# A change to a kernel

A Trainium2 kernel in raw Bass. Each change is traced through the code before it is run; then its result is given, and at the end why.

## The inputs

From the reference program:

~~~python
D_MODEL = 1024
BATCH = 1
SEQ = 256
DEPTH = 1
DEC_BATCH = 1
DEC_SEQ = 1024
PAST_LEN = 128
SSD_D_INNER = 1024
SSD_HEAD_DIM = 64
SSD_N_HEADS = SSD_D_INNER // SSD_HEAD_DIM
SSD_N_GROUPS = 2
SSD_D_STATE = 64
SSD_CONV = 5
SSD_CHUNK = 128
SSD_CONV_DIM = SSD_D_INNER + 2 * SSD_N_GROUPS * SSD_D_STATE
ATTN_HEADS = 8
ATTN_HEAD_DIM = 64
ATTN_V_DIM = 2 * ATTN_HEAD_DIM
ATTN_QK_WIDTH = ATTN_HEADS * 2 * ATTN_HEAD_DIM
ATTN_V_WIDTH = ATTN_HEADS * ATTN_V_DIM
Q_BLOCK = 128
REL_BUCKETS = 32
REL_MAX_DIST = 128
PEER_N_KEYS = 128
PEER_N_EXPERTS = PEER_N_KEYS * PEER_N_KEYS
PEER_HEADS = 8
PEER_D_KEY = 128
PEER_TOPK = 16
PEER_TOKEN_BLOCK = 128
IN_WIDTH = SSD_D_INNER + SSD_CONV_DIM + 2 * SSD_N_HEADS + 2 * ATTN_QK_WIDTH + ATTN_V_WIDTH + 2 * D_MODEL
EPS = 1e-6
kernel_name = "hybrid_ssd_diffattn_peer_encoder"
~~~

The reference program's inputs, by name, type and shape:

~~~text
x_prompt: float32 [1, 256, 1024]
x_sample: float32 [1, 1024, 1024]
rel_bias: float32 [32, 8]
norm1_gain: float32 [1, 1024]
w_in: float32 [1, 1024, 7456]
conv_w: float32 [1, 5, 1, 1280]
conv_b: float32 [1, 1280]
dt_bias_f: float32 [1, 16]
dt_bias_b: float32 [1, 16]
a_log_f: float32 [1, 16]
a_log_b: float32 [1, 16]
d_skip: float32 [1, 16]
ssd_norm_gain: float32 [1, 1024]
w_ssd_proj: float32 [1, 1024, 1024]
q_norm_gain: float32 [1, 64]
k_norm_gain: float32 [1, 64]
lambda_q1: float32 [1, 64]
lambda_k1: float32 [1, 64]
lambda_q2: float32 [1, 64]
lambda_k2: float32 [1, 64]
subln_gain: float32 [1, 128]
w_attn_proj: float32 [1, 1024, 1024]
w_out: float32 [1, 1024, 1024]
norm2_gain: float32 [1, 1024]
peer_w_q: float32 [1, 1024, 1024]
peer_sub_keys: float32 [1, 2, 128, 64]
peer_u: float32 [1, 16384, 1024]
peer_v: float32 [1, 16384, 1024]
~~~

## The kernel

This version passes the check below. Parts that the changes do not touch are left out, as marked.

~~~python
import math
from contextlib import ExitStack
import concourse.bass as bass
from concourse import mybir
F32 = mybir.dt.float32
U32 = mybir.dt.uint32
ALU = mybir.AluOpType
ACT = mybir.ActivationFunctionType
AX = mybir.AxisListType
P = 128
D = 1024
DC = D // P
# ... lines 13 to 18 left out
SSD_HEADS, SSD_HD, STATE = 16, 64, 64
# ... lines 20 to 24 left out
KEYS, TOPK, PHEADS = 128, 16, 8
# ... lines 26 to 29 left out
DB = TD // P
# ... lines 31 to 38 left out
        ins.then_inc(self.sem, 1)
        self.n += 1
    def settle(self):
        self.eng.wait_ge(self.sem, self.n)
    def link(self, ins):
        self.step(ins)
        self.settle()
class Consts:
    def __init__(self, nc):
        self.nc, self.own = nc, []
    def semaphore(self, name):
        self.own.append(self.nc.alloc_semaphore(name=name))
        return self.own[-1]
    def software_semaphore(self, name):
        return self.nc.alloc_semaphore(name=name)
    def end_stage(self):
        self.nc.clear_and_free_semaphores(self.own)
        self.nc.all_engine_barrier()
        self.own = []
def constants(nc, ctx):
    c = Consts(nc)
    c.ident = ctx.enter_context(nc.sbuf_tensor("ident", [P, P], F32))
    c.ones = ctx.enter_context(nc.sbuf_tensor("ones", [P, P], F32))
    c.exchange = ctx.enter_context(nc.sbuf_tensor("exchange", [P, P], F32))
    filled = ctx.enter_context(nc.semaphore("c_filled"))
    shaped = ctx.enter_context(nc.semaphore("c_shaped"))
    with nc.Block() as block:
        @block.gpsimd
        def _(pool):
            pool.memset(c.ones[:], 1.0).then_inc(filled, 1)
            pool.wait_ge(filled, 1)
            pool.affine_select(out=c.ident[:], in_=c.ones[:], compare_op=ALU.is_equal, fill=0.0, base=0,
                               pattern=[[-1, P]], channel_multiplier=1).then_inc(shaped, 1)
            pool.affine_select(out=c.exchange[:], in_=c.ones[:], compare_op=ALU.is_equal, fill=0.0, base=1 - P,
# ... lines 73 to 78 stand in the diff
        sem = c.semaphore
        FR = mybir.dt.float32r
        PASSES = ((0, 0), (0, 1), (1, 0))
        opening = sb("opening", [P, 2 * (PADW + CONVW)])
        x_in = [opening[:, b * D:(b + 1) * D] for b in range(2)]
        x_nrm = [opening[:, (2 + b) * D:(3 + b) * D] for b in range(2)]
        pad = [opening[:, b * PADW:(b + 1) * PADW] for b in range(2)]
        conv = [opening[:, 2 * PADW + b * CONVW:2 * PADW + (b + 1) * CONVW] for b in range(2)]
        cw, cb = sb("cw", [P, CONV_TILES, CONV]), sb("cb", [P, CONV_TILES])
        g1 = sb("g1", [P, DC])
        ms, rt = sb("ms", [P, 2]), sb("rt", [P, 2])
        xt = [opening[:, 4 * D + q * 512:4 * D + (q + 1) * 512].rearrange("p (a b) -> p a b", a=4) for q in range(2)]
        xn = [sb(f"xn{j}", [P, DC, T], FR) for j in range(2)]
        VD = D + 2 * SSD_HEADS
        VN = VD // 3
        raw = [sb(f"w_raw{b}", [P, VD]) for b in range(2)]
        w = [[sb(f"w_tile{b}{j}", [P, DC, P], FR) for j in range(2)] for b in range(2)]
        wv = [sb(f"wv{j}", [P, DC, VD], FR) for j in range(2)]
        out = [sb(f"proj_out{b}", [P, T]) for b in range(2)]
        x_sq = out[0][:, 0:D]
        turned = [ctx.enter_context(nc.psum_tensor(f"turned{b}", [P, 4, P], F32)) for b in range(2)]
        acc = [ctx.enter_context(nc.psum_tensor(f"proj_acc{b}", [P, 3, 512], F32)) for b in range(2)]
        g1_in = sem("p_g1_in")
        x_loaded = [sem(f"p_x_loaded{b}") for b in range(2)]
        sq_done, rt_done, rc_done = sem("p_sq_done"), sem("p_rt_done"), sem("p_rc_done")
        ms_done, x_scaled, x_turned = sem("p_ms_done"), sem("p_x_scaled"), sem("p_x_turned")
        xt_done, x_hi = sem("p_xt_done"), sem("p_x_hi")
        x_lo = [sem(f"p_x_lo{q}") for q in range(2)]
        raw_in = [sem(f"p_raw_in{b}") for b in range(2)]
        w_hi, w_lo = sem("p_w_hi"), sem("p_w_lo")
        tile_done = [sem(f"p_tile_done{b}") for b in range(2)]
        evacuated = [sem(f"p_evacuated{b}") for b in range(2)]
        stored = [c.software_semaphore(f"p_stored{b}") for b in range(2)]
        conv_in, halo_done = sem("p_conv_in"), sem("p_halo_done")
        conv_step, conv_done, silu_done = sem("p_conv_step"), sem("p_conv_done"), sem("p_silu_done")
        HALF = PROJ_TILES // 2
# ... lines 115 to 117 left out
        accf = [a.rearrange("p a b -> p (a b)") for a in acc]
# ... lines 119 to 132 left out
        with nc.Block() as block:
            @block.sync
            def _(sp):
# ... lines 136 to 160 left out
                sp.dma_start(v32[:], vec32.unsqueeze(0).broadcast_to([P, 2, 32])).then_inc(v32_in, 16)
# ... lines 162 to 169 left out
            def _(act):
# ... lines 171 to 257 left out
                for j in range(VB):
                    act.wait_ge(tile_done[0], V0 + j + 1)
                    act.wait_ge(stored[0], (V0 + j) * 16)
                    nc.scalar.activation(dt_raw[:, 2 * j, :], acc[0][:, 2, step_cols], ACT.Copy)
                    nc.scalar.activation(thirds(out[0]), acc[0][:, :, 0:VN], ACT.Copy).then_inc(evacuated[0], 1)
# ... lines 263 to 276 left out
            def _(dve):
                dve.wait_ge(g1_in, 16)
                def scale_turned(n):
                    for q in range(2):
# ... lines 281 to 283 left out
                        nc.vector.tensor_tensor(xt[q][:], turned[q][:], g1[:, 4 * q:4 * q + 4].unsqueeze(2).broadcast_to([P, 4, P]),
# ... lines 285 to 332 left out
                for j in range(VB):
                    dve.wait_ge(tile_done[1], V0 + j + 1)
                    dve.wait_ge(stored[1], (V0 + j) * 16)
                    nc.vector.tensor_copy(dt_raw[:, 2 * j + 1, :], acc[1][:, 2, step_cols])
                    nc.vector.tensor_copy(thirds(out[1]), acc[1][:, :, 0:VN]).then_inc(evacuated[1], 1)
# ... lines 338 to 342 left out
                dc.link(nc.vector.tensor_tensor(tf[0], dt_raw[:], v32[:, 0:1, :].broadcast_to([P, TB, 32]), ALU.add))
# ... lines 344 to 355 left out
                dc.link(nc.vector.tensor_tensor(a_dt[:], dt[:], acol[:].unsqueeze(1).broadcast_to([P, TB, 32]), ALU.mult))
# ... lines 357 to 360 left out
            def _(pe):
                def tile_part(s, b, half):
# ... lines 363 to 368 left out
                    for k in range(half * HV, (half + 1) * HV):
                        for i, (p, q) in enumerate(PASSES):
                            last = nc.tensor.matmul(acc[b][:, s, 0:tn], w[b][p][:, k, :], xn[q][:, k, t0:t0 + tn],
# ... lines 372 to 375 left out
                for n in range(TB):
# ... lines 377 to 379 left out
                    for q in range(2):
                        if n:
                            pe.wait_ge(xt_done, 2 * n + q - 1)
                        for j in range(4):
                            last = nc.tensor.transpose(turned[q][:, j, :], x_nrm[n % 2][:, (4 * q + j) * P:(4 * q + j + 1) * P], c.ident[:])
# ... lines 385 to 387 left out
                def tile(b):
                    for k in range(DC):
                        for i, (p, q) in enumerate(PASSES):
                            for s, (t0, tn) in enumerate(SPANS):
                                last = nc.tensor.matmul(acc[b][:, s, 0:tn], w[b][p][:, k, :], xn[q][:, k, t0:t0 + tn],
# ... lines 393 to 402 left out
                for tb in range(TB):
                    b = tb % 2
                    pe.wait_ge(evacuated[b], V0 + tb // 2)
                    for k in range(DC):
                        for i, (p, q) in enumerate(PASSES):
                            x_part = xn[p][:, k, tb * P:(tb + 1) * P]
                            st = dict(start=(k == 0 and i == 0), stop=(k == DC - 1 and i == 2))
                            for s in range(3):
                                last = nc.tensor.matmul(acc[b][:, s, 0:VN], x_part, wv[q][:, k, s * VN:(s + 1) * VN], **st)
# ... lines 412 to 470 left out
def ssd(nc, c, feat, dt_steps, d_col, gain, yn_feat, rpart):
    QUADS, C4 = 4, 4 * SSD_HD
# ... lines 473 to 489 left out
    with ExitStack() as ctx:
        sb = lambda n, s, d=F32: ctx.enter_context(nc.sbuf_tensor(n, s, d))
        ps = lambda n, s: ctx.enter_context(nc.psum_tensor(n, s, F32))
# ... lines 493 to 513 left out
        x_tok = [sb(f"x_tok{b}", [P, TB, C4]) for b in range(2)]
        xw = [[sb(f"xw{j}{d}", [P, C4]) for d in range(2)] for j in range(2)]
        after, before, zero = (t[:, 0:P] for t in (xw[0][0], xw[0][1], xw[1][0]))
        neg_f = [t[:, P:2 * P] for t in (xw[0][0], xw[0][1])]
        pick_f = xw[1][0][:, P:P + 2 * TB]
        prev = [sb(f"prev{b}", [P, TB, C4]) for b in range(2)]
        scan_t = sb("scan_t", [P, C4])
# ... lines 521 to 525 left out
        seg = ps("seg", [P, 4, 512])
        turn_bank = [ps(f"turn_bank{b}", [P, 512]) for b in range(2)]
        py = [ps(f"py{b}", [P, 512]) for b in range(2)]
# ... lines 529 to 534 left out
        qk_sums = py[0][0:ROWS, :]
        root, rinv = (e_all[0:ROWS, j].rearrange("p a b -> p (a b)") for j in range(2))
        state_bank = [t[:, 0:C4] for t in turn_bank], turn_bank[1][:, 0:C4]
        first = [seg[:, j, :] for j in range(4)] + [t[:] for t in turn_bank]
        ring = [seg[:, j, :] for j in range(3)]
        plain = seg[:, 3, :]
        place = {ch: i for i, ch in enumerate(TURN_ORDER)}
        norm_bank = [turn_bank[0][:], turn_bank[1][:], plain[:, 0:256]], [seg[:, 0, :], seg[:, 1, :], seg[:, 2, 0:256]]
# ... lines 543 to 564 left out
        with nc.Block() as block:
# ... lines 566 to 603 left out
            def _(pool):
# ... lines 605 to 609 left out
                sel(upto, c.ones, ALU.is_ge, 0.0, 1, -1)
                sel(since, c.ones, ALU.is_ge, 0.0, -1, 1)
                sel(after, c.ones, ALU.is_gt, 0.0, -1, 1)
                sel(before, c.ones, ALU.is_gt, 0.0, 1, -1)
# ... lines 614 to 623 left out
                nc.gpsimd.tensor_copy(ident_r[:], c.ident[:])
                for d in range(2):
                    nc.gpsimd.tensor_copy(pick_both[:, :, 64 * d:64 * d + 64],
                                          pick_f[:, TB * d:TB * d + TB].unsqueeze(2).broadcast_to([P, TB, 64]))
# ... lines 628 to 638 left out
                def weigh(q, k):
# ... lines 640 to 642 left out
                    for d, ch in enumerate(steps[k]):
                        ins = nc.gpsimd.tensor_tensor(
                            xw[k % 2][d].rearrange("p (h e) -> p h e", h=4), x_tok[q % 2][:, place[ch], :].rearrange("p (h e) -> p h e", h=4),
                            wst[:, d, ch, 4 * q:4 * q + 4].unsqueeze(2).broadcast_to([P, 4, 64]), ALU.mult)
# ... lines 647 to 649 left out
                def skip_of(q):
                    if q >= 2:
                        pool.wait_ge(y_done, (q - 1) * TB)
                    for j in range(2):
                        ins = nc.gpsimd.tensor_scalar(skip[q % 2][j][:], c.ident[:], dcol[:, 2 * q + j:2 * q + j + 1], None, ALU.mult)
# ... lines 655 to 670 left out
            def _(act):
                def keep_turned(q, u):
                    act.wait_ge(x_turned, q * UNITS + u + 1)
                    bank = turn_bank[u % 2] if q == 0 else turn_bank[0]
                    nc.scalar.activation(x_tok[q % 2][:, 2 * u:2 * u + 2, :].rearrange("p a b -> p (a b)"), bank[:],
# ... lines 676 to 685 left out
                for k in range(2 * TB):
                    act.wait_ge(pe_a, TB + 6 + k + 1)
                    nc.scalar.activation(cbT[:, k // TB, k % TB, :], py[k % 2][:, 0:P], ACT.Copy).then_inc(act_a, 1)
# ... lines 689 to 702 left out
                nc.scalar.activation(rows[:], seg[:], ACT.Copy).then_inc(row_hi, 1)
                def keep_y(n):
                    q, ch = divmod(n, TB)
                    act.wait_ge(y_done, n + 1)
                    nc.scalar.activation(y_all[:, 2 * q:2 * q + 2, ch * P:(ch + 1) * P],
                                         py[n % 2][:, 0:2 * P].rearrange("p (a b) -> p a b", a=2), ACT.Copy).then_inc(y_read, 1)
# ... lines 709 to 739 left out
                for k in (6, 7):
                    square_y(k)
                root_of(0)
                for j in range(4, 8):
                    square_qk(j)
                root_of(1)
                for j in range(8, 16):
                    square_qk(j)
                act.wait_ge(qk_root_in, 1)
                nc.scalar.activation(root, root, ACT.Sqrt).then_inc(qk_root, 1)
                act.wait_ge(qk_rinv, 1)
                nc.scalar.activation(rpart[0][0:ROWS, :], rinv, ACT.Copy).then_inc(qk_hi, 1)
            @block.tensor
            def _(pe):
                def turn_x(q, u):
                    if q == 0 and u >= 2:
                        pe.wait_ge(x_tok_done, u - 1)
                    if q:
                        pe.wait_ge(x_tok_done, q * UNITS + u)
                    bank = turn_bank[u % 2] if q == 0 else turn_bank[0]
                    for i, ch in enumerate(TURN_ORDER[2 * u:2 * u + 2]):
                        for j in range(2):
                            last = nc.tensor.transpose(bank[:, (2 * i + j) * P:(2 * i + j + 1) * P],
                                                       xT[q % 3][j][:, ch * P:(ch + 1) * P], c.ident[:])
                    last.then_inc(x_turned, 1)
                def states(q, k):
                    g = q // 2
                    pe.wait_ge(xw_done, q * NS + k + 1)
                    if q:
                        pe.wait_ge(scanned, q * NS + k)
                    elif k >= 2:
                        pe.wait_ge(scanned, k - 1)
                    bank = state_bank[1] if q else state_bank[0][k % 2]
                    for d, ch in enumerate(steps[k]):
# ... lines 774 to 779 stand in the diff
                pe.wait_ge(bc_in, 32)
                for ch in range(TB):
                    if ch >= 2:
                        pe.wait_ge(dve_a, ch - 1)
                    nc.tensor.transpose(py[ch % 2][:, 0:P], bT[:, ch * P:(ch + 1) * P], c.ident[:]).then_inc(pe_a, 1)
                pe.wait_ge(masks, 2)
                pe.wait_ge(dve_a, TB)
                pe.wait_ge(steps_in, 16)
                pe.wait_ge(x_tok_done, UNITS)
                for bank, m, d in zip(first, (upto, since, after, before, c.ones, c.ones), (0, 1, 0, 1, 0, 1)):
                    nc.tensor.matmul(bank[:, 0:160], m[:],
                                     a[:, :, 16 * d:16 * d + 16], start=True, stop=True).then_inc(pe_a, 1)
                for k in range(2 * TB):
                    g, ch = k // TB, k % TB
                    half = slice(64 * g, 64 * g + 64)
                    if k >= 2:
                        pe.wait_ge(act_a, 1 + k - 1)
                    nc.tensor.matmul(py[k % 2][:, 0:P], bT[half, ch * P:(ch + 1) * P], cT[half, ch * P:(ch + 1) * P],
                                     start=True, stop=True).then_inc(pe_a, 1)
                    if k == 1:
                        pe.wait_ge(cs_spread, 1)
                        pe.wait_ge(dve_a, TB + 2)
                        pe.wait_ge(act_a, 1)
                    if 1 <= k <= 16:
                        head = k - 1
                        last = nc.tensor.transpose(seg[:, head // 4, head % 4 * P:(head % 4 + 1) * P], cs_set[:, head, :], c.ident[:])
                        if head == 15:
# ... lines 807 to 812 stand in the diff
                    q, ch = divmod(n, TB)
                    if n:
                        pe.wait_ge(ecs_done, n)
                    nc.tensor.matmul(plain, pick_both[:, ch, :], rows[:, q, :], start=True, stop=True).then_inc(cs_done, 1)
                    for d in range(2):
                        at = 2 * n + d
                        if at >= 3:
                            pe.wait_ge(exp_done, at - 2)
                        one = pick_r[:, d * TB + ch:d * TB + ch + 1]
                        nc.tensor.matmul(ring[at % 3], one.broadcast_to([P, P]), rows[:, q, :], start=True, stop=False)
                        nc.tensor.matmul(ring[at % 3].rearrange("p (a b) -> p a b", a=4), ident_r[:],
                                         neg[d][:].unsqueeze(1).broadcast_to([P, 4, P]), start=False, stop=True).then_inc(masked, 1)
                def outputs(n):
                    q, ch = divmod(n, TB)
                    if ch == 0:
                        pe.wait_ge(scanned, (q + 1) * NS)
                    pe.wait_ge(m_done, n + 1)
                    pe.wait_ge(ce_done, n + 1)
                    if n >= 2:
                        pe.wait_ge(y_read, n - 1)
                    pe.wait_ge(skip_done, q + 1)
                    for h in range(4):
                        if h % 2 == 0:
                            j = h // 2
                            nc.tensor.matmul(py[n % 2][:, j * P:(j + 1) * P], skip[q % 2][j][:], xT[q % 3][j][:, ch * P:(ch + 1) * P],
                                             start=True, stop=False)
                        o = py[n % 2][64 * (h % 2):64 * (h % 2) + 64, (h // 2) * P:(h // 2 + 1) * P]
                        nc.tensor.matmul(o, x_tok[q % 2][:, place[ch], h * 64:(h + 1) * 64], e[n % EB][0][:, h, :], start=False, stop=False)
                        last = nc.tensor.matmul(o, prev[q % 2][:, ch, h * 64:(h + 1) * 64], ecs[n % EB][:, h, :], start=False, stop=True)
                    last.then_inc(y_done, 1)
                pe.wait_ge(masks, 6)
                pe.wait_ge(row_lo, 1)
                for n in range(2):
                    cumulate(n)
                for n in range(2, LAST + 3):
# ... lines 848 to 861 left out
                    if LAST - 4 <= n < LAST:
                        k = n - LAST + 4
                        pe.wait_ge(sq_done, k + 1)
                        for s, (t0, tn) in enumerate(SPANS[0:2]):
                            nc.tensor.matmul(norm_bank[0][s], c.ones[:], y_sq[k][:, t0:t0 + tn], start=(k == 0), stop=(k == 3))
                    if n == LAST:
                        pe.wait_ge(ecs_done, LAST)
                        t0, tn = SPANS[2]
                        for k in range(4):
                            last = nc.tensor.matmul(norm_bank[0][2], c.ones[:], y_sq[k][:, t0:t0 + tn], start=(k == 0), stop=(k == 3))
# ... lines 872 to 884 left out
                for k in range(4, 8):
                    pe.wait_ge(sq_done, k + 1)
                    for s, (t0, tn) in enumerate(SPANS):
                        last = nc.tensor.matmul(norm_bank[1][s], c.ones[:], y_sq[k][:, t0:t0 + tn], start=(k == 4), stop=(k == 7))
# ... lines 889 to 892 left out
            def _(dve):
# ... lines 894 to 896 left out
                for ch in range(TB):
                    dve.wait_ge(pe_a, ch + 1)
                    nc.vector.tensor_copy(b_tok[:, ch, :], py[ch % 2][:, 0:P]).then_inc(dve_a, 1)
# ... lines 900 to 919 left out
                def decay(q, k):
                    if q * NS + k:
                        dve.wait_ge(scanned, q * NS + k)
                    for d, ch in enumerate(steps[k]):
                        r = slice(64 * d, 64 * d + 64)
                        ins = nc.vector.tensor_tensor(h4(scan_t[r, :]), h4(prev[q % 2][r, ch, :]),
                                                      dec[r, ch, 4 * q:4 * q + 4].unsqueeze(2).broadcast_to([64, 4, 64]), ALU.mult)
                    dq.step(ins)
                def advance(q, k):
# ... lines 929 to 932 left out
                    bank = state_bank[1] if q else state_bank[0][k % 2]
                    for d, ch in enumerate((steps[k][0] + 1, steps[k][1] - 1)):
                        r = slice(64 * d, 64 * d + 64)
                        ins = nc.vector.tensor_tensor(prev[q % 2][r, ch, :], scan_t[r, :], bank[r, :], ALU.add)
                    ins.then_inc(scanned, 1)
                def matrix(n):
                    q, ch = divmod(n, TB)
                    dve.wait_ge(ecs_done, n + 1)
                    nc.vector.tensor_tensor(ecs[n % EB][:], ecs[n % EB][:],
                                            cdup[:, q // 2:q // 2 + 1, ch * P:(ch + 1) * P].broadcast_to([P, 4, P]),
# ... lines 943 to 946 left out
                    nc.vector.tensor_tensor(m, m, cbT[:, q // 2:q // 2 + 1, ch, :].broadcast_to([P, 4, P]),
# ... lines 948 to 959 left out
                nc.vector.tensor_tensor(rows[64:P], seg[64:P], rows[64:P].bitcast(F32), ALU.subtract).then_inc(row_lo, 1)
# ... lines 961 to 1004 left out
def attention(nc, c, feat, v_tok, rel_bias, bucket_hot, q_gain, k_gain, lam_vecs, sub_gain, rpart, o_feat):
    LEFT = SAMPLE - P
    STRIP = LEFT + SAMPLE
    RT = 2 * SAMPLE
# ... lines 1009 to 1024 left out
    HALF = n_uses // 2
# ... lines 1026 to 1029 left out
    with ExitStack() as ctx:
        sb = lambda n, s, d=F32: ctx.enter_context(nc.sbuf_tensor(n, s, d))
        ps = lambda n, s: ctx.enter_context(nc.psum_tensor(n, s, F32))
# ... lines 1033 to 1060 left out
        sc = ps("sc", [P, 4, 512])
        tr = [ps(f"tr{b}", [P, 4, P]) for b in range(2)]
        po = [ps(f"po{b}", [P, 512]) for b in range(2)]
        PO = (0, 0, 1)
        scf = sc.rearrange("p a b -> p (a b)")
# ... lines 1066 to 1085 left out
        with nc.Block() as block:
            @block.sync
            def _(sp):
                for dst, src in ((rel[:], rel_bias), (hot, bucket_hot)):
                    sp.dma_start(dst, src).then_inc(tab_in, 16)
                def load_small():
                    for dst, src in ((qg[:], q_gain), (kg[:], k_gain), (sg_[:], sub_gain)):
                        sp.dma_start(dst, src).then_inc(small_in, 16)
                    sp.dma_start(lamv[:], lam_vecs.unsqueeze(0).broadcast_to([P, 4, HD])).then_inc(small_in, 16)
# ... lines 1095 to 1163 left out
            def _(act):
# ... lines 1165 to 1176 left out
                def keep_output(g, h):
                    q0, qn = groups[g][0], groups[g][1]
                    act.wait_ge(pv_done[g], h + 1)
                    nc.scalar.activation(o_all[:, bass.ds(h, 1), q0:q0 + qn].rearrange("p a t -> p (a t)"),
                                         po[PO[g]][:, 0:qn], ACT.Copy).then_inc(po_read[PO[g]], 1)
# ... lines 1182 to 1192 left out
                        elif not first:
                            turn_copy(NB - LAG + n, h - 1)
                        act.wait_ge(nmx_done, h * NB + n + 1)
                        for m in range(2):
                            nc.scalar.activation(e[b][m][:, 0:keys], e[b][m][:, 0:keys], ACT.Exp, bias=nmx[b][:, m:m + 1],
                                                 accum_out=sm[b][:, m:m + 1]).then_inc(exp_done, 1)
                        if n:
                            scale_rest(n - 1, h)
                        elif not first:
                            scale_rest(NB - 1, h - 1)
                        if n == 2 and not first:
                            keep_output(1, h - 1)
                        if n == 6:
                            keep_output(0, h)
                        if n == 7 and not first:
                            keep_output(2, h - 1)
                head(0, first=True)
                with act.Fori(1, HEADS) as h:
                    head(h)
                scale_rest(NB - 1, HEADS - 1)
                for n in range(NB - LAG, NB):
                    turn_copy(n, HEADS - 1)
                for g in (1, 2):
                    keep_output(g, HEADS - 1)
                for h in range(HEADS):
                    if h >= 2:
                        act.wait_ge(osum, h - 1)
                    if h == 0:
                        act.wait_ge(po_read[0], 2 * HEADS)
                        act.wait_ge(po_read[1], HEADS)
                    nc.scalar.activation(raw[h % 2][:], o_all[:, h, :], ACT.Square).then_inc(osq, 1)
                act.wait_ge(root_in, 1)
                nc.scalar.activation(root[:], root[:], ACT.Sqrt).then_inc(root_done, 1)
                act.wait_ge(rinv_done, 1)
# ... lines 1227 to 1236 stand in the diff
                    if not isinstance(h, int) or h:
                        for m in range(2):
                            pe.wait_ge(sc_read[m], NB * h)
                    for r in range(6):
                        t0, tn = SPANS[r % 3]
                        if r >= 4:
                            pe.wait_ge(spread_read, 6 * h + r - 3)
                        for j in range(2):
                            rows = slice(32 * (r % 3), 32 * (r % 3) + 32)
                            last = nc.tensor.matmul(sc[:, r % 4, 0:tn], pick_st[rows, r // 3, :], rpart[j][rows, 0:tn],
                                                    start=(j == 0), stop=(j == 1))
                        last.then_inc(spread, 1)
                def scores(n, h):
                    q0, k0, keys = blocks[n][:3]
                    kn = min(512, keys)
                    for s in range(0, keys, 512):
                        for m in range(2):
                            rows = slice(64 * m, 64 * m + 64)
                            if s == 0 and n:
                                pe.wait_ge(sc_read[m], NB * h + n)
                            last = nc.tensor.matmul(sc[:, 2 * m + s // 512, 0:kn], nq[rows, q0:q0 + P],
                                                    nk[rows, k0 + s:k0 + s + kn], start=True, stop=True)
                            if s + kn == keys:
                                last.then_inc(sc_done[m], 1)
                def turn(n, h):
                    pe.wait_ge(w_done, NB * h + n + 1)
                    for u, k, nk in uses[n]:
                        if u >= 2 or not isinstance(h, int) or h:
                            pe.wait_ge(tr_read[u % 2], HALF * h + u // 2)
                        for j in range(nk):
                            last = nc.tensor.transpose(tr[u % 2][:, j, :], e[n % EB][0][:, (k + j) * P:(k + j + 1) * P], c.exchange[:])
                        last.then_inc(tr_done[u % 2], 1)
                    pe.nop().then_inc(w_turned, 1)
                def values(g, h, part=0, parts=1):
                    _, qn, k0, keys = groups[g]
                    q = 1 if g else 0
                    chunks = keys // P
                    if part == 0:
                        pe.wait_ge(v_in[q], 16 * (h + 1))
                        if g or not isinstance(h, int) or h:
                            pe.wait_ge(po_read[PO[g]], (2 * h, 2 * h + 1, h)[g])
                        ends = [u for n in range(last_of[g] + 1) for u, _, _ in uses[n]]
                        for b in range(2):
                            pe.wait_ge(tr_read[b], HALF * h + len([u for u in ends if u % 2 == b]))
                    for k in range(part * chunks // parts, (part + 1) * chunks // parts):
                        last = nc.tensor.matmul(po[PO[g]][:, 0:qn], vh[q][:, k, :], wT[g][:, k, :],
                                                start=(k == 0), stop=(k == chunks - 1))
                    if part == parts - 1:
                        last.then_inc(pv_done[g], 1)
                def head(h, first=False, more=True):
# ... lines 1287 to 1292 stand in the diff
                            turn(NB - LAG + n, h - 1)
                        if n < 2 and not first:
                            values(1, h - 1, 2 + n, 4)
                        if 3 <= n < 7 and not first:
                            values(2, h - 1, n - 3, 4)
                        if n == 5:
                            values(0, h)
                    values(1, h, 0, 4)
                    if more:
                        spread_norms(h + 1)
                    turn(NB - LAG, h)
                    values(1, h, 1, 4)
                spread_norms(0)
                head(0, first=True)
                with pe.Fori(1, HEADS - 1) as h:
                    head(h)
                head(HEADS - 1, more=False)
                for n in range(NB - LAG + 1, NB):
                    turn(n, HEADS - 1)
                    values(1, HEADS - 1, n - NB + LAG + 1, 4)
                values(2, HEADS - 1)
                pe.wait_ge(sc_read[1], NB * HEADS)
                pe.wait_ge(tr_read[0], HALF * HEADS)
                pe.wait_ge(pool_c, 9)
                for h in range(HEADS):
                    pe.wait_ge(osq, h + 1)
                    for s, (t0, tn) in enumerate(SPANS):
                        at = ROWS - 1 - 32 * s - h
# ... lines 1321 to 1326 stand in the diff
                    if r >= 4:
                        pe.wait_ge(spread_read, 6 * HEADS + r - 3)
                    for j in range(2):
                        rows = slice(32 * (r % 3), 32 * (r % 3) + 32)
                        last = nc.tensor.matmul(sc[:, r % 4, 0:tn], pick_or[rows, r // 3, :], rpart[j][rows, 0:tn],
                                                start=(j == 0), stop=(j == 1))
                    last.then_inc(spread, 1)
            @block.vector
            def _(dve):
                dve.wait_ge(small_in, 64)
                lam = Chain(dve, lam_step)
                lam.link(nc.vector.tensor_tensor(lamp[:], lamv[:, 0:4:2, :], lamv[:, 1:4:2, :], ALU.mult))
                lam.link(nc.vector.tensor_reduce(lams[:], lamp[:], AX.X, ALU.add))
                dve.wait_ge(exp_lam, 1)
                lam.link(nc.vector.tensor_tensor(nlam[:], lams[:, 1:2], lams[:, 0:1], ALU.subtract))
                lam.link(nc.vector.tensor_scalar(nlam[:], nlam[:], LAM_INIT, None, ALU.subtract))
                lam.link(nc.vector.tensor_scalar(qg[:], qg[:], HD ** -0.5, None, ALU.mult))
                lam.link(nc.vector.tensor_scalar(sg_[:], sg_[:], 1.0 - LAM_INIT, None, ALU.mult))
                def rest_of_rinv(n):
                    dve.wait_ge(rinv_hi, n)
                    nc.vector.tensor_tensor(rpart[1][0:ROWS, :], rinv[0:ROWS, :], rpart[0][0:ROWS, :].bitcast(F32), ALU.subtract).then_inc(rinv_lo, 1)
                def normalise(h):
                    by_block = lambda t: t.rearrange("p (n q) -> p n q", q=P)
                    dve.wait_ge(k_in, 32 * (h + 1))
                    if not isinstance(h, int) or h:
                        for m in range(2):
                            dve.wait_ge(sc_done[m], NB * h)
                    for r in range(6):
                        t0, tn = SPANS[r % 3]
                        dve.wait_ge(spread, 6 * h + r + 1)
                        dst = by_block(nq[:, t0:t0 + tn])[:, :, ::-1] if r < 3 else by_block(nk[:, t0:t0 + tn])
                        nc.vector.scalar_tensor_tensor(
                            out=dst, in0=by_block(raw[r // 3][:, t0:t0 + tn]), scalar=(qg, kg)[r // 3][:, 0:1],
                            in1=by_block(sc[:, r % 4, 0:tn]), op0=ALU.mult, op1=ALU.mult).then_inc(spread_read, 1)
# ... lines 1361 to 1414 left out
                for r in range(3 * HEADS):
                    h, (t0, tn) = r // 3, SPANS[r % 3]
                    dve.wait_ge(spread, 6 * HEADS + r + 1)
                    ins = nc.vector.scalar_tensor_tensor(out=o_all[:, h, t0:t0 + tn], in0=o_all[:, h, t0:t0 + tn],
                                                         scalar=sg_[:, 0:1], in1=sc[:, r % 4, 0:tn],
# ... lines 1420 to 1424 left out
def mix(nc, c, feat, yn_feat, o_feat, w_ssd, w_attn, w_out, wo, mixed):
# ... lines 1426 to 1428 left out
    with ExitStack() as ctx:
# ... lines 1430 to 1436 left out
        acc = [ctx.enter_context(nc.psum_tensor(f"mx_acc{b}", [P, 3, 512], F32)) for b in range(2)]
        accf = [t.rearrange("p a b -> p (a b)") for t in acc]
# ... lines 1439 to 1448 left out
        with nc.Block() as block:
# ... lines 1450 to 1501 left out
                        act.wait_ge(first_in[k], 16)
                    else:
                        act.wait_ge(piece_in[k % 2], 16 * ((k - DC) // 2 + 1))
                        act.wait_ge(src_used, k - DC + 1)
                    nc.scalar.activation(src[0][:, k % DC, :], landed(k), ACT.Copy).then_inc(src_hi, 1)
                def part_hi(n):
                    act.wait_ge(raw_in[n % 2], 16 * (n // 2 + 1))
                    if n >= 2:
                        act.wait_ge(tile_done, n - 1)
                    nc.scalar.activation(whole(w[n % 2][0]), raw[n % 2][:], ACT.Copy).then_inc(w_hi, 1)
                part_hi(0)
                for k in range(DC):
                    piece_hi(k)
                for n in range(NT - 1):
                    part_hi(n + 1)
                    if n == DC - 1:
                        for k in range(DC, NT):
                            piece_hi(k)
            @block.tensor
            def _(pe):
                def tile(n, b, by_piece=None, last_use=False):
                    pe.wait_ge(w_lo, n + 1)
                    if not isinstance(n, int) or n >= 2:
                        pe.wait_ge(gated, n - 1)
                    for k in range(DC):
                        if by_piece is not None:
                            pe.wait_ge(src_lo, by_piece + k + 1)
                        for i, (p, q) in enumerate(PASSES):
                            for s, (t0, tn) in enumerate(SPANS):
                                last = nc.tensor.matmul(acc[b][:, s, 0:tn], w[b][p][:, k, :], src[q][:, k, t0:t0 + tn],
                                                        start=(k == 0 and i == 0), stop=(k == DC - 1 and i == 2))
                        if last_use and k < DC - 1:
                            last.then_inc(src_used, 1)
                    last.then_inc(tile_done, 1)
# ... lines 1536 to 1541 stand in the diff
                        for b in range(2):
                            tile(2 * i + (base + 1 + b), 1 - b)
                    tile(base + DC - 1, 1, last_use=(base == 0))
            @block.vector
            def _(dve):
                def piece_lo(k):
                    dve.wait_ge(src_hi, k + 1)
                    nc.vector.tensor_tensor(src[1][:, k % DC, :], landed(k), src[0][:, k % DC, :].bitcast(F32),
                                            ALU.subtract).then_inc(src_lo, 1)
                for k in range(DC):
                    piece_lo(k)
                for n in range(NT):
                    if n == DC - 1:
                        for k in range(DC, NT):
                            piece_lo(k)
                    dve.wait_ge(tile_done, n + 1)
                    dve.wait_ge(gate_in[n % 2], 16 * (n // 2 + 1))
                    g = gate[n % 2][:]
                    if n < DC:
                        nc.vector.tensor_tensor(mixed[:, n, :], accf[n % 2][:, 0:T], g, ALU.mult).then_inc(gated, 1)
                    else:
                        nc.vector.tensor_tensor(g, accf[n % 2][:, 0:T], g, ALU.mult).then_inc(gated, 1)
                        dve.wait_ge(gated, n + 1)
                        nc.vector.tensor_tensor(mixed[:, n - DC, :], mixed[:, n - DC, :], g, ALU.add).then_inc(mixed_done, 1)
                dve.wait_ge(mixed_done, DC)
def route(nc, c, x, wo, gain2, xn, w_q, keys, h_tok, hn_tok, routed, xn2_feat, expert_tok, gate_tok):
    SLOTS = PHEADS * TOPK
    RUNS = ((0, 1, 0, 16), (1, 3, 16, 8), (4, 4, 40, 4), (8, 8, 56, 1))
    CANDS = 64
    assert all((a0 + 1) * (bn + 1) > TOPK for a0, _, _, bn in RUNS) and TOPK == 16
    with ExitStack() as ctx:
        sb = lambda n, s, d=F32: ctx.enter_context(nc.sbuf_tensor(n, s, d))
        ps = lambda n, s: ctx.enter_context(nc.psum_tensor(n, s, F32))
        sem = c.semaphore
        wq = sb("r_wq", [P, DC, D])
# ... lines 1577 to 1605 left out
        acc = ps("r_acc", [P, 2, 512])
# ... lines 1607 to 1618 left out
        with nc.Block() as block:
# ... lines 1620 to 1650 left out
            def _(pool):
# ... lines 1652 to 1658 left out
                for n in range(TB - 1):
                    pool.wait_ge(marked[1], n + 1)
                    for j, rows in ((0, slice(0, 8)), (1, slice(8, 16))):
                        pool.wait_ge(marked[j], n + 1)
                        h4 = hit[j].rearrange("p (h s) r -> p h s r", h=PHEADS)
                        nc.gpsimd.tensor_tensor(h4, h4, topf[:, rows, :].unsqueeze(2).broadcast_to([P, PHEADS, TOPK, TOPK]),
# ... lines 1665 to 1740 left out
            def _(pe):
                def add_up(n):
                    if n:
                        pe.wait_ge(h_done, n)
                    for k in range(DC):
                        for h in range(2):
                            last = nc.tensor.matmul(acc[:, h, :], xn[:, k, n * P:(n + 1) * P], wo[:, k, h * 512:(h + 1) * 512],
                                                    start=(k == 0), stop=(k == DC - 1))
                    last.then_inc(h_sum, 1)
                def turn_rows(n, q):
# ... lines 1751 to 1756 left out
                    for j in range(4):
                        last = nc.tensor.transpose(turn_ps[:, j, :], hn[n % 2][:, (4 * q + j) * P:(4 * q + j + 1) * P], c.ident[:])
# ... lines 1759 to 1780 left out
                def turn(n):
# ... lines 1782 to 1786 left out
                    for j, t in enumerate((pick[0][:], pick[1][:], gates[n % 2].rearrange("p h s -> p (h s)"))):
                        last = nc.tensor.transpose(turn_ps[:, j, :], t, c.ident[:])
# ... lines 1789 to 1818 left out
            def _(dve):
                dve.wait_ge(rank_done, 1)
                PER = 12
                def sum_rows(n):
# ... lines 1823 to 1825 left out
                    nc.vector.tensor_tensor(xb[b][:], acc.rearrange("p a b -> p (a b)"), xb[b][:], ALU.add).then_inc(h_done, 1)
# ... lines 1827 to 1832 left out
                def finish(n):
# ... lines 1834 to 1839 left out
                    if n < GB:
                        nc.vector.tensor_tensor(gate_tok[:, n, :].rearrange("p (h s) -> p h s", h=PHEADS), gate[:],
                                                gsum[:].unsqueeze(2).broadcast_to([P, PHEADS, TOPK]), ALU.mult)
                    nc.vector.tensor_tensor(gate[:], gate[:], gsum[:].unsqueeze(2).broadcast_to([P, PHEADS, TOPK]),
                                            ALU.mult).then_inc(gate_done, 1)
                def block_of(n, more):
# ... lines 1846 to 1889 left out
                    for a0, an, at, bn in RUNS:
                        nc.vector.tensor_tensor(cand[:, :, at:at + an * bn].rearrange("p h (a b) -> p h a b", a=an),
                                                top[:, 0:8, a0:a0 + an].unsqueeze(3).broadcast_to([P, PHEADS, an, bn]),
                                                top[:, 8:16, 0:bn].unsqueeze(2).broadcast_to([P, PHEADS, an, bn]), ALU.add)
# ... lines 1894 to 1913 left out
                    nc.vector.tensor_tensor(gate[:], best[:], best[:, :, 0:1].broadcast_to([P, PHEADS, TOPK]),
                                            ALU.subtract).then_inc(shift_done, 1)
                    settle()
                    nc.vector.tensor_tensor(hit[0][:], begins[:].unsqueeze(1).broadcast_to([P, SLOTS, TOPK]),
                                            posf[0][:].unsqueeze(2).broadcast_to([P, SLOTS, TOPK]), ALU.is_le).then_inc(marked[0], 1)
# ... lines 1919 to 1927 left out
                    nc.vector.tensor_tensor(hit[1][:], rank[:].unsqueeze(1).broadcast_to([P, SLOTS, TOPK]),
                                            posf[1][:].unsqueeze(2).broadcast_to([P, SLOTS, TOPK]), ALU.is_equal).then_inc(marked[1], 1)
# ... lines 1930 to 1933 left out
                def fold_last(j):
# ... lines 1935 to 1937 left out
                    nc.vector.tensor_tensor(h4, h4, topf[:, rows, :].unsqueeze(2).broadcast_to([P, PHEADS, TOPK, TOPK]),
# ... lines 1939 to 1955 left out
def spread_gates(nc, c, routed, routed_stored, gates):
    GRP = 4
    RING = 4
# ... lines 1959 to 1965 left out
    with ExitStack() as ctx:
# ... lines 1967 to 1973 left out
        first = [sb(f"g_first{b}", [P, GRP, KEYS]) for b in range(RING)]
        second = [sb(f"g_second{b}", [P, GRP, KEYS]) for b in range(RING)]
        out = [sb(f"g_out{b}", [P, KEYS, P]) for b in range(2)]
        acc = [ctx.enter_context(nc.psum_tensor(f"g_acc{b}", [P, GRP, KEYS], F32)) for b in range(RING)]
# ... lines 1978 to 1987 left out
        with nc.Block() as block:
# ... lines 1989 to 2035 left out
            def _(dve):
# ... lines 2037 to 2039 left out
                def marks(i):
                    for h in range(STAGES):
                        n = STAGES * i + h
                        dve.wait_ge(staged, n + 1)
                        for p in range(RING):
                            dve.wait_ge(summed[p], n)
                            nc.vector.tensor_tensor(first[p][:], key_ps[:].unsqueeze(1).broadcast_to([P, GRP, KEYS]),
                                                    now[h][:, 0, p * GRP:(p + 1) * GRP].unsqueeze(2).broadcast_to([P, GRP, KEYS]), ALU.is_equal)
# ... lines 2048 to 2055 left out
            def _(pe):
                with pe.Fori(0, DB * ROUNDS) as n:
                    for p in range(RING):
# ... lines 2059 to 2063 left out
                        for j in range(GRP):
                            last = nc.tensor.matmul(acc[p][:, j, :], first[p][:, j, :], second[p][:, j, :], start=True, stop=True)
                        last.then_inc(summed[p], 1)
            @block.scalar
            def _(act):
# ... lines 2069 to 2081 left out
                def keep(n, b, j, g):
# ... lines 2083 to 2085 left out
                    nc.scalar.activation(dst, acc[p].rearrange("a t b -> a b t"), ACT.Copy).then_inc(kept[p], 1)
# ... lines 2087 to 2111 left out
def experts(nc, c, xs, xn2_feat, h_tok, hn_tok, gates, gates_stored, gain2_row, expert_tok, gate_tok, u_exp, v_exp, u_rows, y):
# ... lines 2113 to 2117 left out
    HALF = D // 2
    HELD = 4
    ORING = 4
    OT, RT = 2 * DB, 2 * (DB - 1)
# ... lines 2122 to 2127 left out
    bank = lambda t, odd: (RT * odd + ring(t)) % ORING
    assert 2 * RT % ORING == 0 and RB % GB == 0 and TURN % 2 == 0
    with ExitStack() as ctx:
        sb = lambda n, s, d=F32: ctx.enter_context(nc.sbuf_tensor(n, s, d))
        ps = lambda n, s: ctx.enter_context(nc.psum_tensor(n, s, F32))
# ... lines 2133 to 2144 left out
        acc = sb("e_acc", [P, DB, D])
        ph = [ps(f"e_ph{b}", [P, 512]) for b in range(2)]
        held = ps("e_held", [P, D])
        po = [ps(f"e_po{q}", [P, HALF]) for q in range(ORING)]
# ... lines 2149 to 2164 left out
        with nc.Block() as block:
            @block.sync
            def _(sp):
# ... lines 2168 to 2179 left out
                sp.dma_start(row[0][:], gain2_row.broadcast_to([P, D])).then_inc(gain_in, 16)
# ... lines 2181 to 2186 left out
                for s, (lo, n) in enumerate(((0, NEAR // 2), (NEAR // 2, DB - NEAR // 2))):
                    sp.dma_start(acc[:, lo:lo + n, :], h_tok[GT + lo * P:GT + (lo + n) * P, :].rearrange("(c p) n -> p c n", p=P)).then_inc(h_in[s], 16)
# ... lines 2189 to 2217 left out
                for n in range(DB):
# ... lines 2219 to 2222 left out
                    sp.dma_start(y[GT + n * P:GT + (n + 1) * P, :], acc[:, n, :]).then_inc(y_out, 16)
# ... lines 2224 to 2290 left out
            def _(pe):
# ... lines 2292 to 2302 left out
                def second_product(p, t, odd, first, last):
# ... lines 2304 to 2311 left out
                    else:
                        out = po[bank(t, odd)][:]
# ... lines 2314 to 2353 left out
            def _(dve):
# ... lines 2355 to 2382 left out
                def add_output(p, t, odd, first=False):
# ... lines 2384 to 2387 left out
                    a = acc[:, t // 2, t % 2 * HALF:(t % 2 + 1) * HALF]
                    dve.wait_ge(o_done, OT * p + t + 1)
                    nc.vector.tensor_tensor(a, a, po[bank(t, odd)][:], ALU.add).then_inc(o_added, 1)
# ... lines 2391 to 2496 left out
                for half in range(2):
                    a = acc[:, HELD, half * HALF:(half + 1) * HALF]
                    dve.wait_ge(o_done, (PAIRS - 1) * OT + 2 * HELD + half + 1)
                    nc.vector.tensor_tensor(a, a, held[:, half * HALF:(half + 1) * HALF], ALU.add).then_inc(o_held, 1)
def encoder_block(nc, a, y):
# ... lines 2502 to 2510 left out
    with ExitStack() as ctx:
        expert_tok = ctx.enter_context(nc.sbuf_tensor("expert_tok", [P, GB, KEYS], U32))
        gate_tok = ctx.enter_context(nc.sbuf_tensor("gate_tok", [P, GB, KEYS], F32))
        with ExitStack() as front:
# ... lines 2515 to 2524 left out
            with nc.sbuf_tensor("xn2", [P, DC, T], F32) as xn2, nc.sbuf_tensor("wo", [P, DC, D], F32) as wo:
# ... lines 2526 to 2541 left out
    first = (0, 1, 2, 3, 4, 5, 6, 7, 8, 12, 16, 23, 32, 46, 64, 91)
# ... lines 2543 to 2593 left out
~~~

## The check

Each version is built for the chip and then run in the instruction-level simulator with its race detector on. The run must end, and the outputs must be finite and agree with the reference within bounds. A version can fail by a data race, a semaphore race, a deadlock, NaN or inf, wrong values, a read of memory that it has not written, or a refusal by the build. The simulator fills memory that was never written with NaN and refuses most reads of bytes that still belong to an earlier tile.

## Change 1, to the kernel above

~~~diff
--- before.py
+++ after.py
@@ -73,6 +73,9 @@
                                pattern=[[1, P]], channel_multiplier=1).then_inc(shaped, 1)
             pool.wait_ge(shaped, 2)
     return c
+def keep_clocked(nc, c, bank, cols, times):
+    for _ in range(times):
+        nc.tensor.matmul(bank, c.ident[:], c.ones[:, 0:1].broadcast_to([P, cols]), start=True, stop=True)
 def project(nc, c, x, gain1, w_feat, w_v, conv_w, conv_b, vec32, feat, v_tok, dt_steps):
     with ExitStack() as ctx:
         sb = lambda n, s, d=F32: ctx.enter_context(nc.sbuf_tensor(n, s, d))
@@ -774,6 +777,7 @@
                         last = nc.tensor.matmul(bank[64 * d:64 * d + 64, :], b_tok[:, ch, 64 * g:64 * g + 64], xw[k % 2][d][:],
                                                 start=True, stop=True)
                     last.then_inc(states_done, 1)
+                keep_clocked(nc, c, seg[:, 0, :], 512, 7)
                 pe.wait_ge(x_in[0], 32)
                 for u in range(UNITS):
                     turn_x(0, u)
@@ -807,6 +811,8 @@
                             last.then_inc(row_sums, 1)
                     if k >= 4 and k % 2 == 0:
                         states(0, (k - 4) // 2)
+                        keep_clocked(nc, c, turn_bank[0][:, C4:2 * C4], C4, 1)
+                keep_clocked(nc, c, turn_bank[0][:, C4:2 * C4], C4, 4)
                 pe.wait_ge(act_a, 1 + 2 * TB)
                 pe.wait_ge(dve_a, TB + 3)
                 def cumulate(n):
@@ -1227,10 +1233,12 @@
                 nc.scalar.activation(rpart[0][0:ROWS, :], rinv[0:ROWS, :], ACT.Copy).then_inc(rinv_hi, 1)
             @block.tensor
             def _(pe):
+                keep_clocked(nc, c, po[1][:], 512, 3)
                 pe.wait_ge(tab_in, 32)
                 for j in range(4):
                     last = nc.tensor.matmul(sc[0:HEADS, j, :], rel[:], hot[:, j * 512:(j + 1) * 512], start=True, stop=True)
                 last.then_inc(tab_done, 1)
+                keep_clocked(nc, c, po[1][:], 512, 4)
                 pe.wait_ge(tab_copied, 1)
                 def spread_norms(h):
                     pe.wait_ge(picked, h + 1)
@@ -1287,6 +1295,8 @@
                     pe.wait_ge(spread_read, 6 * h + 6)
                     for n in range(NB):
                         scores(n, h)
+                        if first and n < 5:
+                            keep_clocked(nc, c, po[1][:], 512, 4 if n == 1 else 1)
                         if n >= LAG:
                             turn(n - LAG, h)
                         elif n and not first:
@@ -1321,6 +1331,7 @@
                         last = nc.tensor.matmul(sums[:, 0:tn], col_one[:, at:at + ROWS], raw[h % 2][:, t0:t0 + tn],
                                                 start=(h == 0 and s == 0), stop=(h == HEADS - 1 and s == len(SPANS) - 1))
                     last.then_inc(osum, 1)
+                keep_clocked(nc, c, sc[:, 3, :], 512, 7)
                 pe.wait_ge(rinv_lo, 1)
                 for r in range(3 * HEADS):
                     t0, tn = SPANS[r % 3]
@@ -1536,6 +1547,7 @@
                     if last_use:
                         pe.wait_ge(tile_done, n + 1)
                         pe.nop().then_inc(src_used, 1)
+                keep_clocked(nc, c, acc[1][:, 0, :], 512, 7)
                 for base in (0, DC):
                     tile(base, 0, by_piece=base)
                     with pe.Fori(0, DC // 2 - 1) as i:
~~~

### Trace

1. The diff, in order.
- New helper `keep_clocked`: fp32 matmuls of `c.ident` against a broadcast column of `c.ones`, start and stop set, no semaphore.
- `ssd`, opening: 7 into `seg[:, 0, :]`.
- `ssd`, in the k loop: 1 into `turn_bank[0][:, C4:2 * C4]` after each `states(0, ...)`, then 4 more after the loop.
- `attention`, opening: 3, then 4, into `po[1]`.
- `attention`, in `head`: 4 at n = 1 and 1 at each of n = 0, 2, 3, 4, into `po[1]`, only when `first`.
- `attention`, tail: 7 into `sc[:, 3, :]`.
- `mix`, opening: 7 into `acc[1][:, 0, :]`.

2. Are the operands legal? Stationary is [128,128], moving is [128,512] or [128,256] with step 0, both F32 in SBUF. Output is at most 512 fp32, which is 2048 bytes, one bank. The code already feeds a stride-0 operand to a matmul (`one.broadcast_to([P, P])`). `ident` and `ones` are filled in the first block. Each result is 1.0, so finite. Legal.

3. `seg[:, 0, :]` at the opening of `ssd`. The next printed use of that bank is the `first` loop's matmul with start=True, on the same queue. Its readers wait for `pe_a`, incremented later. The Trainium skill (PSUM page) says MATMULs start and complete in program order. That overwrite is ordered.

4. `turn_bank[0]`, columns 256 to 511. C4 = 4 * 64 = 256, so `state_bank[0]` is columns 0 to 255 of `turn_bank[0]` and `turn_bank[1]`. The bytes are disjoint. Each `turn_bank` is 512 fp32, exactly one bank, so both halves of `turn_bank[0]` share a bank and all four quadrants.

5. Who else uses that bank in this loop? First the earlier users: `keep_turned` is covered by `pe.wait_ge(x_tok_done, UNITS)`; the `first` matmul's columns 0 to 159 were filled before the k = 1 waits on `cs_spread`, `dve_a` and `act_a`. Their exact reader lines are left out. The state reader is printed: `bank = state_bank[1] if q else state_bank[0][k % 2]` followed by `tensor_tensor(prev[...], scan_t[r, :], bank[r, :], ALU.add)` and `then_inc(scanned, 1)`.

6. First trip, k = 4: `states(0, 0)` writes `turn_bank[0][:, 0:256]` and its last matmul increments `states_done` to 1. VectorE's `advance(0, 0)` must then read that result. TensorE proceeds at once to the filler, writing `turn_bank[0][:, 256:512]`. Does a wait separate the two? `keep_clocked` has none, and none is printed between the calls. The read needs the state matmul only, so neither side precedes the other.

7. Second trip, k = 6: `states(0, 1)` has state index 1, so neither the `q` wait nor `elif k >= 2` applies. It writes `turn_bank[1]`; the filler writes `turn_bank[0]` again while `advance(0, 0)` may still be reading. Middle trip, k = 8: `states(0, 2)` waits `scanned >= 1`, closing `advance(0, 0)`, but the filler after it is unordered against `advance(0, 2)`. At k = 10, `states(0, 3)` waits `scanned >= 2`, which leaves `advance(0, 2)` open beside the next filler. The four after the loop also precede any further wait on `scanned` in the printed lines.

8. Do disjoint columns excuse this? The Trainium skill's PSUM page says a TensorE write and a VectorE read in one bank and quadrant raise a collision even on disjoint columns, and asks for guards by bank and quadrant. The passing `states` obeys that: it reuses a bank only after `scanned`. The filler steps around it.

9. Does start=True spoil a state? The bits of `turn_bank[0]` are cleared, data is kept, and each state matmul is itself start and stop. No sum is open, so values survive.

10. `po[1]` in `attention`. `PO = (0, 0, 1)`, so only group 2 uses it; in the first head `values(2, ...)` is excluded by `not first`, and `keep_output(2, ...)` likewise. `values(0, h)` at n = 5 goes to `po[0]`. Nothing reads `po[1]` until a later `pv_done[2]`.

11. `sc[:, 3, :]` at the tail. `pe.wait_ge(sc_read[1], NB * HEADS)` covers the last score readers of banks 2 and 3. The definition of `sums` is left out; the wait on `tr_read[0]` beside it fits a home in `tr[0]`. The following r = 3 spread overwrites with start=True.

12. `acc[1][:, 0, :]` in `mix`: first reader waits `tile_done` 2, after a tile that begins with start=True. In order.

13. Forecast: the one fault is the filler in `turn_bank[0]` against VectorE's `advance(0, k)`, same bank and quadrants, with no ordering wait on any trip. Data stay correct by bytes, so only a detector that works by byte range would let it through. A PSUM bank conflict is the expected first failure.

Verdict before the run: it fails with a data race (chance of passing: 27 in 100).

### Result

The version failed with a data race.

~~~text
PsumBankConflict: PSUM bank conflict (core 0): DVE READ(turn_bank0) and the earlier PE WRITE(turn_bank0) both use PSUM bank 4, partitions 0-31, and nothing orders them: the earlier instruction is PE instruction #4455 and engine DVE is only synchronized with PE instructions through #4454.
Prior Instruction I-3706 :  PE Matmult out=[dt.float32@turn_bank0_set+256:[[512, 128], [1, 256]]] in=[dt.float32@ones_set:[[128, 128], [0, 256]], dt.float32@ident_set:[[128, 128], [1, 128]]] start_tensor_calc=True stop_tensor_calc=True tile_size=(128, 128) tile_position=(0, 0) 
Current Instruction I-4999 : DVE TensorTensor wait:S[s_states_done]>=1 out=[dt.float32@prev0_set+256:[[2560, 64], [1, 256]]] in=[dt.float32@scan_t_set:[[256, 64], [1, 256]], dt.float32@turn_bank0_set:[[512, 64], [1, 256]]] op=AluOpType.add 
~~~

## Trying a fix

Steps 6 to 8 found this: PE #4455 (I-3706) is the filler at `turn_bank0`+256, and `advance`'s DVE read (I-4999) waits only for `s_states_done`>=1, through #4454. Both filler sites need a bank whose reader is finished; `py`, guarded by `act_a`, delays the next states least.

~~~diff
--- before.py
+++ after.py
@@ -812,6 +812,8 @@
                     if k >= 4 and k % 2 == 0:
                         states(0, (k - 4) // 2)
-                        keep_clocked(nc, c, turn_bank[0][:, C4:2 * C4], C4, 1)
-                keep_clocked(nc, c, turn_bank[0][:, C4:2 * C4], C4, 4)
+                        pe.wait_ge(act_a, 1 + k)
+                        keep_clocked(nc, c, py[1][:, C4:2 * C4], C4, 1)
+                pe.wait_ge(act_a, 2 * TB)
+                keep_clocked(nc, c, py[0][:, C4:2 * C4], C4, 4)
                 pe.wait_ge(act_a, 1 + 2 * TB)
                 pe.wait_ge(dve_a, TB + 3)
~~~

At even k, `act_a` at 1 + k covers copy k - 1, the last reader of `py[1]`; trip k + 1 makes the same wait anyway. After the loop, 2 * TB covers copy 2 * TB - 2 in `py[0]`. Neither wait needs later PE work, so no deadlock is added. The next use of either bank starts afresh. What remains is a hidden conflict at another filler whose neighbours are left out, such as `sc[:, 3, :]` beside `sums`. Chance of passing: 86 in 100.

The patched version passed the check.

The run confirms that both former `turn_bank[0]` sites are cured: `act_a` separates each filler from `py`'s last reader. It was not run on a chip. The fillers no longer fill the stretch before those waits; after the loop, `py[0]` behind the existing `pe.wait_ge(act_a, 1 + 2 * TB)` would need no added wait. "delays the next states least" is unproven: nothing printed compares the places. The forecast's worry about `sums` was a guess at left-out lines.

## Why change 1 failed

The Trainium skill's PSUM page and the message both judge by bank and partitions, so disjoint columns do not excuse the filler.

In the passing kernel nothing wrote that bank between a state matmul and its reader, since `states` reuses a bank only after `scanned`.

On a chip an overlap raises `PSUM_COLLISION`, and the PSUM page says that colliding reads mostly return wrong data.

The trace in hindsight. The forecast was right. Steps 5 and 6 decided it, with the very pair in the message; step 8 supplied the bank rule. Recounted, the `scanned` values of step 7 hold (1 at k = 8, 2 at k = 10). Step 13's "Data stay correct by bytes" is false for a chip, where a colliding read can return wrong data. Step 9's "values survive" holds for the written bits alone. Step 5 left the readers of the `first` sums, and step 11 the home of `sums`, on left-out lines. The result settles the doubt over disjoint columns. The patched version keeps the other fillers and passed, so the order that steps 3, 10, 11 and 12 find for them stands in the simulator; the run does not show where `sums` lies.

To carry over. When a filler matmul is added to the unused columns of a PSUM bank, check that every other engine's access to that bank and quadrant is ordered against it, including the reader just released by the preceding matmul's increment.
